# A change to a kernel

A Trainium2 kernel in raw Bass. Each change is traced through the code before it is run; then its result is given, and at the end why.

## The inputs

From the reference program:

~~~python
D_MODEL = 1024
BATCH = 1
SEQ = 256
DEPTH = 2
HEAD_DIM = 64
N_MIX_HEADS = D_MODEL // HEAD_DIM
A_Q_HEADS = N_MIX_HEADS // 2
A_KV_HEADS = 2
B_Q_HEADS = N_MIX_HEADS - A_Q_HEADS
B_KV_HEADS = 2
MIX_WIDTH = (A_Q_HEADS + B_Q_HEADS) * HEAD_DIM
QA_W = A_Q_HEADS * HEAD_DIM
KVA_W = A_KV_HEADS * HEAD_DIM
QB_W = B_Q_HEADS * HEAD_DIM
KVB_W = B_KV_HEADS * HEAD_DIM
IN_WIDTH = QA_W + 2 * KVA_W + QB_W + 2 * KVB_W
SPLITS = [QA_W, QA_W + KVA_W, QA_W + 2 * KVA_W, QA_W + 2 * KVA_W + QB_W,
          QA_W + 2 * KVA_W + QB_W + KVB_W]
BLOCK = 128
WINDOW = 128
GRID_W = 64
ROPE_THETA = 10000.0
ROPE_FREQS = HEAD_DIM // 4
PEER_HEADS = 8
PEER_NKEYS = 128
PEER_EXPERTS = PEER_NKEYS * PEER_NKEYS
PEER_DKEY = 256
PEER_TOPK = 16
PEER_CHUNK = 128
DEEPNORM_ALPHA = (2.0 * DEPTH) ** 0.25
DEEPNORM_BETA = (8.0 * DEPTH) ** -0.25
LN_EPS = 1e-5
RMS_EPS = 1e-6
NEG_INF = -1e30
DEPTH_2 = 1
CTX_LEN = 256
H_RET = 4
RET_DK = 128
RET_DV = 128
RET_W = H_RET * RET_DV
H_GDN = 4
def setup_inputs(seed=0):
    out = dict(first_inputs(seed))
    for name, value in second_inputs(seed + 1).items():
        if name != "x":
            out[name + "_2"] = value
    return out
def setup_inputs(seed=0):
    import zlib
    import numpy as np
    out = dict(_drawn_inputs(seed))
    spreads = {}
    factors = {'qn_g': 5.567,
     'kn_g': 4.302,
     'sink': 8.0,
     'gn_a_g': 3.649,
     'gn_b_g': 3.804,
     'norm_mix_post_2': 4.389,
     'norm_ffn_post_2': 6.248,
     'ret_gn_w_2': 5.081,
     'gdn_norm_w_2': 3.755}
    for name, (base, spread) in spreads.items():
        noise = np.random.default_rng([zlib.crc32(name.encode()), seed]).standard_normal(out[name].shape)
        drawn = base * np.exp(spread * noise) if base else spread * noise
        out[name] = jnp.asarray(drawn.astype(out[name].dtype))
    for name, factor in factors.items():
        out[name] = (out[name] * factor).astype(out[name].dtype)
    return out
~~~

## The kernel

This version passes the check below. Parts that the changes do not touch are left out, as marked.

~~~python
import concourse.bass as bass
from concourse import mybir
from contextlib import ExitStack
from itertools import chain
P = 128
ALU = mybir.AluOpType
ACT = mybir.ActivationFunctionType
F32 = mybir.dt.float32
U32 = mybir.dt.uint32
AX = mybir.AxisListType.X
T, D, NC_ = 256, 1024, 2
LAYERS = 2
# ... lines 13 to 16 left out
class Counts:
# ... lines 18 to 21 left out
    def put(self, name, sem, value):
        self.table[name] = (sem, value)
# ... lines 24 to 32 left out
class Engine:
    def __init__(self, e, sem, at):
        self.e, self.sem, self.at, self.n, self.seen = e, sem, at, 0, {}
    def wait_ge(self, sem, value):
        if value and self.seen.get(sem.num, 0) < value:
            self.seen[sem.num] = value
            self.e.wait_ge(sem, value)
    def done(self, ins, *names):
        ins.then_inc(self.sem, 1)
        self.n += 1
        self.tell(*names)
    def tell(self, *names):
        for name in names:
            self.at.put(name, self.sem, self.n)
class Vector(Engine):
    def tt(self, o, a, b, op, *names, chain=True):
        if chain:
            self.wait_ge(self.sem, self.n)
        self.done(self.e.tensor_tensor(o, a, b, op), *names)
    def ts(self, o, a, s1, s2, op0, op1, *names, chain=True):
        if chain:
            self.wait_ge(self.sem, self.n)
        if op1 is None:
            self.done(self.e.tensor_scalar(o, a, s1, None, op0), *names)
        else:
            self.done(self.e.tensor_scalar(o, a, s1, s2, op0, op1), *names)
# ... lines 59 to 61 left out
        self.done(self.e.scalar_tensor_tensor(out=o, in0=a, scalar=s, in1=b, op0=op0, op1=op1), *names)
# ... lines 63 to 65 left out
    def cp(self, o, a, *names):
        self.wait_ge(self.sem, self.n)
        self.done(self.e.tensor_copy(o, a), *names)
    def fill(self, o, x, *names):
        self.wait_ge(self.sem, self.n)
        self.done(self.e.memset(o, x), *names)
# ... lines 72 to 76 left out
        self.done(self.e.max(out=o, in_=a), *names)
# ... lines 78 to 83 left out
        self.done(self.e.match_replace(out=o, in_to_replace=m, in_values=a, imm_value=x), *names)
class Scalar(Engine):
    def act(self, o, a, f, *names, chain=True, **k):
        if chain:
            self.wait_ge(self.sem, self.n)
        self.done(self.e.activation(o, a, f, **k), *names)
    def cp(self, o, a, *names):
        self.act(o, a, ACT.Copy, *names)
class Gpsimd(Engine):
    def tt(self, o, a, b, op, *names):
        self.wait_ge(self.sem, self.n)
        self.done(self.e.tensor_tensor(o, a, b, op), *names)
class Tensor(Engine):
# ... lines 97 to 107 left out
    def mm(self, o, lhsT, rhs, start=True, stop=True):
        return self.e.matmul(o, lhsT, rhs, start=start, stop=stop, skip_group_check=True)
    def tr(self, o, src, ident):
        return self.e.transpose(o, src, ident)
def bc(a, axis, n):
    u = a.unsqueeze(axis)
    s = list(u.shape)
    s[axis] = n
    return u.to_broadcast(s)
def heads(a, n):
    return a.rearrange("p (h x) -> p h x", h=n)
# ... lines 119 to 133 left out
SUMS, OTHERS = ((0, 1), (2, 3)), (4, 5, 6, 7)
# ... lines 135 to 146 left out
def idle(n):
    for _ in range(n):
        yield
class Side:
    def __init__(self, x, ar, o, t, rows, convs, convs2=(), convs3=()):
        def v(name, n, form, **k):
            return ar(o[name], 1024 * n).rearrange(form, **k)
        self.x, self.tag, self.ar, self.t = x, "x" if x else "ctx", ar, t
# ... lines 155 to 162 left out
    def T(self, i, n=1):
# ... lines 164 to 168 left out
def expert_steps():
    r = []
    for i in range(8):
        r += [(8 + 2 * i, 9 + 2 * i), tuple(range(32 + 4 * i, 36 + 4 * i)), (i,)]
# ... lines 173 to 182 stand in the diff
           if 0 <= t < len(steps) for i in range(len(steps[t]))] for steps in WAVES]
PIECE_OF = [{x: n for n, x in enumerate(pieces)} for pieces in PIECES]
class MoeSide:
    def __init__(self, ar, modT, iu):
        two = lambda o, n: ar(o, n).rearrange("p (c n) -> p c n", c=2)
        self.Wt, self.sg, self.bi, self.Mk = (two(128 * i, 128) for i in range(4))
        self.g8, self.m8, self.kp = ar(512, 64), ar(576, 8), ar(584, 8)
        self.gsum, self.ssum, self.big = ar(592, 8), ar(600, 8), ar(608, 64)
        self.TW = ar(672, 256).rearrange("p (c e x) -> p c e x", c=2, x=2)
# ... lines 192 to 207 stand in the diff
    ctx = ExitStack()
    with ctx:
        def sb(name, n, dt=F32):
            return ctx.enter_context(nc.sbuf_tensor(name, [P, n], dt))
        def sem(name):
            return ctx.enter_context(nc.semaphore(name))
        y_dram = out.rearrange("(c p) n -> p c n", p=P)
        s_pe, s_dve, s_act, s_pool, s_sp = (sem(f"{x}_done") for x in ("pe", "dve", "act", "pool", "sp"))
        s_in, s_out = sem("inputs_loaded"), sem("output_stored")
        s_x0, s_cst = [sem(f"x{c}_loaded") for c in range(2)], sem("constants_loaded")
        ring_sems = [sem(f"ring{i}_loaded") for i in range(RING)]
        gath_sems = [sem(f"gather{i}_landed") for i in range(GATHERS)]
        piece_sems = [[sem(f"piece{w}_{i}_loaded") for i in range(PLACES)] for w in range(2)]
        s_post = sem("post_loaded")
# ... lines 222 to 230 stand in the diff
        ring = sb("ring", RING * 1024)
        arena = sb("arena", ARENA)
        cst = sb("cst", CONST_COLS)
        small = sb("small", 1000)
        idx_u = sb("idx_u", 256, U32)
        iu = sb("iu", 512, U32)
# ... lines 237 to 239 left out
        def tile_of(*name):
            return banks[where.get(name, 0)]
        h = h_sb[:, :].rearrange("p (c n) -> p c n", c=2)
        hT = hT_sb[:, :].rearrange("p (k t) -> p k t", k=8)
        def C(name):
            o, n = CONST_AT[name]
            return cst[:, o:o + n]
        ident = C("ident")
# ... lines 248 to 253 left out
        def ar(o, n):
            assert o + n <= ARENA
            return arena[:, o:o + n]
# ... lines 257 to 267 left out
        be = sm(16).rearrange("p (c n) -> p c n", c=2)
# ... lines 269 to 274 left out
        at = Counts()
# ... lines 276 to 304 left out
        def tensor_program(pe):
            def fresh(*name, among=range(8)):
                b, old = pe.bank(*name, among=among)
                if old:
                    pe.wait_ge(*at("out", *old))
                return b
# ... lines 311 to 325 left out
            def rows_mm(tag, xT, w, n, *ready, nk=8, woff=0, wstride=512, grain=8, among=range(8)):
                yield
                bs = [fresh(*tag, c, among=among) for c in range(2)]
# ... lines 329 to 346 left out
            def attention(l):
# ... lines 348 to 357 left out
                for i in range(3):
                    pe.wait_ge(*at("loaded", "w_in", l, i))
                    for c in range(2):
                        b = fresh("proj", l, i, c)
                        for k0 in (0, 4):
                            pe.wait_ge(*at("out", "hT", 2 * l, c, k0))
# ... lines 364 to 466 left out
            def peer(l, background):
# ... lines 468 to 475 left out
                def queries(i, c):
                    b = fresh("q", l, i, c)
                    pe.wait_ge(*at("loaded", "wq", l, i))
                    for k0 in (0, 4):
                        pe.wait_ge(*at("out", "hT", s, c, k0))
# ... lines 481 to 517 left out
                for n in range(256):
                    if n % 128 == 0:
                        two = [fresh("acc", l, n // 128, x, among=SUMS[n // 128]) for x in range(2)]
# ... lines 521 to 686 left out
            def second():
# ... lines 688 to 734 left out
            def gate_rows(tag, scr, among=range(8)):
                for i in range(2):
                    b = fresh(tag, "gate", i, among=among)
                    pe.wait_ge(*at(tag, "gate", i))
                    for j in range(4):
                        t = pe.mm(b[:, j * P:(j + 1) * P], scr[:, j * P:(j + 1) * P], ident)
                    pe.done(t, ("ps", tag, "gate", i))
                    yield
            def moe():
# ... lines 744 to 775 left out
                def shared_down():
# ... lines 777 to 779 left out
                    for c in range(2):
                        for n in range(2):
                            b = fresh("ysh", c, n, among=rest)
                            for f in range(2):
                                t = pe.mm(b[:, :], hv[:, f, c * P:(c + 1) * P],
                                          R(16, 2)[:, f * 1024 + n * 512:f * 1024 + n * 512 + 512], f == 0, f == 1)
                            pe.done(t, ("ps", "ysh", c, n))
                    pe.tell(("used", "w_sh"))
                by_rank = [fresh("by rank", x) for x in range(2)]
                pe.wait_ge(*at("permutation"))
                for c in range(2):
                    pe.wait_ge(*at("out", "RWT", c))
                    for x in range(2):
# ... lines 793 to 799 stand in the diff
                        n = P // len(rs)
                        for x, r in enumerate(rs):
                            for c in range(2):
                                t = pe.mm(b[n * x:n * x + n, 2 * col:2 * col + 2], m.OH[:, c, e, n * x:n * x + n],
                                          m.TW[:, c, r, :], c == 0, c == 1)
# ... lines 805 to 834 stand in the diff
                            for i in range(len(steps[s])):
                                pe.wait_ge(*at("loaded", "piece", wave, s, part, i))
                            for k in range(4 * part, 4 * part + 4):
                                for i in range(len(steps[s])):
                                    t = pe.mm(b[n * i:n * i + n, :], x[:, k * P + n * i:k * P + n * i + n],
                                              piece(wave, s, part, i)[:, (k % 4) * 512:(k % 4) * 512 + 512], k == 0, k == 7)
# ... lines 841 to 854 stand in the diff
                        for o in range(2):
                            for f in range(2):
                                for i in range(len(steps[s])):
                                    w = piece(wave, s, 2, i)
                                    t = pe.mm(bs[o][n * i:n * i + n, :], x[:, f * P + n * i:f * P + n * i + n],
# ... lines 860 to 865 stand in the diff
                            up(s)
                        next(more, None)
                        if s + 1 < len(steps):
                            turn(s + 1)
                        if s >= 1:
# ... lines 871 to 883 stand in the diff
                    slots_again()
                    experts(1, iter(()))
# ... lines 886 to 891 stand in the diff
                    peer(l, context_states())
                else:
                    peer(l, chain(context_rows(), conv_features(ctx_side, hcT, ctx_side.conv_blocks, 0, OTHERS)))
            second()
        def vector_program(v):
            def take(o, *name):
                v.wait_ge(*at("ps", *name))
                v.cp(o, tile_of(*name)[:, :], ("out", *name))
            def take_kt(dst, tag, c, k0):
                v.wait_ge(*at("ps", *tag, c, k0))
                v.cp(dst[:, k0:k0 + 4, c * P:(c + 1) * P],
# ... lines 903 to 926 left out
            def layer_norm_parts(s, chunks, g, b, names):
                sums, q, r = st["sum"], st["ss"], st["rs"]
# ... lines 929 to 937 left out
                part = slice(chunks[0], chunks[-1] + 1)
# ... lines 939 to 950 left out
            def attention(l):
# ... lines 952 to 963 left out
                if l:
                    v.wait_ge(*at("features stored"))
# ... lines 966 to 971 left out
                def rope(c):
                    cos, sin = C("cos1"), C("sin1")
                    ss, rs = asm[f"ss{c}"], asm[f"rs{c}"]
# ... lines 975 to 994 left out
                    x1, x2 = xv[:, :, :, 0, :], xv[:, :, :, 1, :]
# ... lines 996 to 1033 left out
                def squared(br, c):
                    m, tmp = mix[:, c, br * 512:(br + 1) * 512], ar(8192 + 2048 * (2 * c + 1 - br), 512)
                    ss, rs = (asm[f"{x}{c}"][:, 8 * br:8 * br + 8] for x in ("ms", "mr"))
# ... lines 1037 to 1039 left out
                def normed(br, c):
                    m, rs = mix[:, c, br * 512:(br + 1) * 512], asm[f"mr{c}"][:, 8 * br:8 * br + 8]
# ... lines 1042 to 1093 left out
            def peer(l, background):
                SC2, OH = ar(4096, 1024), ar(5120, 1024)
                vv, iif = ar(8224, 128), ar(8352, 128)
                tv, f1, f2, x1, x2 = (ar(8480 + 64 * i, 64) for i in range(5))
# ... lines 1098 to 1158 left out
                first = finish(0)
# ... lines 1160 to 1179 left out
            def mod_columns(g):
                v.wait_ge(*at("ps", "mod columns", g))
                pv = tile_of("mod columns", g)[:, 0:32].rearrange("p (j s) -> p j s", s=2)
                part = slice(16 * g, 16 * g + 16)
# ... lines 1184 to 1237 left out
            def conv_features(s, kinds, lane):
                cw = smalls["conv"].rearrange("p (j f) -> p j f", j=3)
                raw, cv, scr2 = s.conv_scratch(lane)
                ss, rs = (sc8[x + ("", "2", "3")[lane]][:, 0:4] for x in ("css", "crs"))
# ... lines 1242 to 1284 left out
            def gdn_chunk(s, dr, c, TT, smalls3):
# ... lines 1286 to 1312 left out
                v.wait_ge(*at(*g, "exp D"))
# ... lines 1314 to 1404 left out
            def second():
# ... lines 1406 to 1491 left out
            def gate_rows(tag, gate, gb, scr, w):
                for i in range(2):
                    for j in range(4):
                        k = 4 * i + j
                        v.cp(scr[:, j * P:(j + 1) * P], gate[:, k:k + 1].to_broadcast([P, P]), (tag, "gate", i))
                    yield
                    take(gb[:, i * 512:(i + 1) * 512], tag, "gate", i)
                v.wait_ge(*at("loaded", tag, "post"))
                v.tt(gb, gb, w, ALU.mult, (tag, "gated"))
# ... lines 1501 to 1503 left out
            def add_gated(tag, y, gb):
                for c in range(2):
                    v.wait_ge(*at(tag, "sq", c))
                    v.ts(st["rs"][:, c:c + 1], st["ss"][:, c:c + 1], 1.0 / D, 1e-6, ALU.mult, ALU.add, (tag, "var", c))
                for c in range(2):
                    v.wait_ge(*at(tag, "rstd", c))
                    v.stt(y[:, c, :], y[:, c, :], st["rs"][:, c:c + 1], gb, ALU.mult, ALU.mult)
                    v.tt(h[:, c, :], h[:, c, :], y[:, c, :], ALU.add, (tag, "h", c))
            def moe():
                m = moe_side
                ffn_gated = hT_sb[:, D:2 * D]
# ... lines 1515 to 1562 left out
                v.ts(m.Pm, m.rank, m.colm, None, ALU.is_equal, None, ("permutation",))
                for i, (rank, n) in enumerate(CAPACITIES):
# ... lines 1565 to 1567 left out
                v.cp(flag[:, 0:1], m.ssum[:, 0:1], ("over",))
                v.wait_ge(*at("ps", "by rank", 0))
                bt = [tile_of("by rank", x)[:, 0:128].rearrange("p (c e) -> p c e", c=2) for x in range(2)]
                v.cp(m.rkp, bt[0], ("out", "by rank", 0))
                v.cp(m.TW[:, :, :, 1], bt[1], ("out", "by rank", 1))
                def one_hots(chunk, first, by):
                    if chunk > 1:
                        v.wait_ge(*at("used", "onehot", 0, chunk - 2))
                    size = P // by
                    for c in range(2):
                        o = m.OH[:, c, 4 * (chunk % 2):4 * (chunk % 2) + 4, :].rearrange("p e (x s) -> p (e x) s", x=by)
# ... lines 1579 to 1594 stand in the diff
                        yield
                        if g < 2:
                            one_hots(3 * g + 1, 32 + 16 * g, 4)
# ... lines 1598 to 1613 stand in the diff
                        v.wait_ge(*(at("used", "onehot", 1, k - 8) if k > 7 else at("used", "onehot", 0, LAST_CHUNK)))
                        by = len(rs)
                        for c in range(2):
# ... lines 1617 to 1627 stand in the diff
                        v.wait_ge(*at("ps", "xT", wave, s, 0))
                        if s >= 2:
                            v.wait_ge(*at("ps", "up", wave, s - 2))
                        for j in range(4):
                            v.ts(m.XT[s % 2][:, j * P:(j + 1) * P], tile_of("xT", wave, s, 0)[:, j * P:(j + 1) * P],
                                 gs2[:, j:j + 1], m.sh2[:, j:j + 1], ALU.mult, ALU.add, ("out", "xT", wave, s, 0), chain=False)
                    def up(s):
                        g, hd = m.sgm[s % 2], m.hid[s % 2]
                        ps = tile_of("up", wave, s)
                        v.wait_ge(*at("up sigmoid", wave, s))
                        v.tt(g, g, ps[:, 0:256], ALU.mult)
                        if s >= 2:
                            v.wait_ge(*at("ps", "hT", wave, s - 2))
                        v.tt(hd, g, ps[:, 256:512], ALU.mult, ("out", "up", wave, s), ("hidden", wave, s))
                    def turn_hidden(s):
                        v.wait_ge(*at("ps", "hT", wave, s))
                        if s >= 2:
                            v.wait_ge(*at("ps", "down", wave, s - 2, 1))
# ... lines 1646 to 1658 stand in the diff
                            up(s)
                        next(more, None)
                        if s + 1 < len(steps):
                            turn(s + 1)
                        if s >= 1:
# ... lines 1664 to 1669 stand in the diff
                v.tt(m.hsh, m.ysh[:, 0, 0:512], m.ysh[:, 0, 512:1024], ALU.mult)
                v.tt(m.hsh, m.hsh, m.ysh[:, 1, 0:512], ALU.mult, ("hidden", "shared"))
                for c in range(2):
# ... lines 1673 to 1696 stand in the diff
            for l in range(LAYERS):
                attention(l)
                if l:
                    peer(l, context_states())
                else:
                    peer(l, chain(context_rows(), conv_features(ctx_side, ctx_side.conv_blocks, 0)))
            second()
        def scalar_program(a):
            def take(o, *name):
                a.wait_ge(*at("ps", *name))
                a.cp(o, tile_of(*name)[:, :], ("out", *name))
            def take_kt(dst, tag, c, k0):
                a.wait_ge(*at("ps", *tag, c, k0))
                a.cp(dst[:, k0:k0 + 4, c * P:(c + 1) * P],
# ... lines 1711 to 1739 left out
            def attention(l):
# ... lines 1741 to 1773 left out
                def modulation(*blocks):
                    if l == 0:
                        for i in blocks:
                            a.wait_ge(*at("ps", "mod", i))
                            if i >= 4:
                                a.wait_ge(*at("ps", "mod columns", i // 4 - 1))
# ... lines 1780 to 1854 left out
            def row_features(s):
                for name, i, _ in s.row_blocks:
                    yield from idle(5 if i and not s.x else 3)
                    X = s.Rk if name == "Rk" else s.Rv if name == "Rv" else s.Rq
                    for c in range(2):
                        a.wait_ge(*at("ps", s.tag, name, c))
                        a.act(X[:, c, :], tile_of(s.tag, name, c)[:, :], ACT.Copy, ("out", s.tag, name, c),
                              scale=P ** -0.5 if name == "Rk" else 1.0)
# ... lines 1863 to 1905 left out
            def gdn_chunk(s, dr, c, TT, smalls3):
# ... lines 1907 to 1911 left out
                a.wait_ge(*at(*g, "D"))
                a.act(Dm, Dm, ACT.Exp, (*g, "exp D"), scale=-1.0)
                a.wait_ge(*at("ps", *g, "kk"))
                for hd in range(4):
                    a.act(kk[:, hd * P:(hd + 1) * P], tile_of(*g, "kk")[:, hd * P:(hd + 1) * P], ACT.Copy, ("out", *g, "kk"),
                          scale=be[:, c, dr * 4 + hd:dr * 4 + hd + 1])
# ... lines 1918 to 1936 left out
            def ret_chunk(s, dr, c, qe, *before):
                g = (s.tag, "ret", dr, c)
                if s.x:
                    for name in before:
                        a.wait_ge(*at(*name))
                    for hd in range(4):
                        a.act(qe[:, hd * P:(hd + 1) * P], C("up1") if dr == 0 else C("down"), ACT.Exp, (*g, "exp"),
                              scale=rd[:, 4 * dr + hd:4 * dr + hd + 1])
# ... lines 1945 to 1965 left out
            def second():
# ... lines 1967 to 2017 left out
            def add_gated(tag, y, scr, *ready):
                a.wait_ge(*at(tag, "gated"))
                rms(tag, scr, y, st["ss"], *ready)
            def moe():
                m = moe_side
                for c in range(2):
                    a.wait_ge(*at("ps", "router", c))
                    a.act(m.sg[:, c, :], tile_of("router", c)[:, 0:64], ACT.Exp, ("router exp", c), ("out", "router", c),
                          scale=-1.0)
# ... lines 2027 to 2036 left out
                def experts(wave):
                    steps = WAVES[wave]
                    def turn(s):
                        a.wait_ge(*at("ps", "xT", wave, s, 4))
                        if s >= 2:
                            a.wait_ge(*at("ps", "up", wave, s - 2))
                        for j in range(4):
                            k = 4 + j
                            a.act(m.XT[s % 2][:, k * P:(k + 1) * P], tile_of("xT", wave, s, 4)[:, j * P:(j + 1) * P],
                                  ACT.Identity, ("out", "xT", wave, s, 4), chain=False,
                                  bias=m.sh2[:, k:k + 1], scale=gs2[:, k:k + 1])
                    def up(s):
                        if s >= 2:
                            a.wait_ge(*at("hidden", wave, s - 2))
                        a.wait_ge(*at("ps", "up", wave, s))
# ... lines 2052 to 2065 stand in the diff
                            up(s)
                        if s + 1 < len(steps):
                            turn(s + 1)
                        if s >= 1:
# ... lines 2070 to 2077 stand in the diff
                    experts(1)
# ... lines 2079 to 2085 stand in the diff
                attention(l)
                if l:
                    peer(l, context_states())
                else:
                    peer(l, chain(context_rows(), conv_features(ctx_side, ctx_side.conv_blocks, 0)))
            second()
        def gpsimd_program(g):
            mhalf = C("mhalf")
# ... lines 2094 to 2120 left out
            def peer(l, background):
                def gather(n):
# ... lines 2123 to 2129 left out
                    g.e.indirect_dma_start(
                        out=landing(n), out_offset=None, in_=d["peer_uv"],
                        in_offset=bass.IndirectOffsetOnAxis(ap=idx_u[:, n:n + 1], axis=0)).then_inc(gath_sems[i], 16)
                    counts[i] += 16
                    at.put(("landed", l, n), gath_sems[i], counts[i])
# ... lines 2135 to 2205 left out
            def second():
                s = x_side
                rsqrt_by_chunk(st["rs"], "hx")
                run(conv_features(s, s.conv_blocks, 0), chain(idle(4), rope_turns(s, "Rq", s.Rq)),
                    chain(idle(7), rope_turns(s, "Rk", s.Rk)), chain(idle(2), conv_features(s, s.conv_blocks2, 1)),
                    chain(idle(5), conv_features(s, s.conv_blocks3, 2)))
# ... lines 2212 to 2220 left out
                rsqrt_by_chunk(st["rs"], "mix")
                rsqrt_by_chunk(st["rs"], "h2")
                moe()
# ... lines 2224 to 2231 stand in the diff
                    def fetch(s):
                        g.wait_ge(*at("x stored"))
                        g.wait_ge(*at("slots", wave, 0 if wave else s // 12))
                        if s >= 4:
                            g.wait_ge(*at("ps", "xT", wave, s - 4, 4))
# ... lines 2237 to 2269 stand in the diff
                    experts(1)
                g.seen = seen
                rsqrt_by_chunk(st["rs"], "ffn")
            g.wait_ge(*at("consts"))
            for c in range(2):
                rsqrt(st["rs"][:, c:c + 1], ("var", 0, c), "rstd", 0, c)
            for l in range(LAYERS):
# ... lines 2277 to 2279 left out
                else:
                    peer(l, chain(context_rows(), conv_features(ctx_side, ctx_side.conv_blocks, 0)))
            second()
        def sync_program(sp):
            def load(o, src, sem, *names, after=()):
                for name in after:
                    sp.wait_ge(*at(*name))
                sp.e.dma_start(o, src).then_inc(sem, 16)
                counts[sem.num] = counts.get(sem.num, 0) + 16
                for name in names:
                    at.put(name, sem, counts[sem.num])
            def block(i, k, src, *names, after=(), sems=ring_sems):
                load(R(i, k)[:, 0:src.shape[-1]], src, sems[i], *names, after=after)
            def row(i, r, *names, after=()):
                block(i, 1, d["rows"][r:r + 1, :].to_broadcast([P, D]), *names, after=after)
            def rows_of(x):
                return x.rearrange("(c p) n -> p c n", p=P)
            def modulate():
                for i in range(12):
                    load(mod_place(i)[:, :], d["w_mod"][i], ring_sems[4 + 4 * (i % 2)], ("loaded", "w_mod", i),
# ... lines 2300 to 2371 left out
            block(16, 2, d["w_down_sh"], ("loaded", "w_sh"))
            block(18, 1, d["router_bias"].to_broadcast([P, 64]), ("loaded", "router bias"), after=[("mix", "gated")])
            m = moe_side
# ... lines 2375 to 2389 stand in the diff
                             after=[("ps", "shared", 1)])
                    if part == 0:
                        e[rank] = sp.e.value_load(m.expert[0:1, rank:rank + 1], min_val=0, max_val=63) if at.known else 0
                    src = d["w_down"][bass.ds(e.pop(rank), 1), :, :] if part == 2 else \
                        d["w_gu"][bass.ds(e[rank], 1), :, 2048 * part:2048 * part + 2048]
                    old = [("used", "piece", wave, *PIECES[wave][n - PLACES][0:2])] if n >= PLACES else before(n)
                    load(piece(wave, s, part, i), src.rearrange("a p n -> (a p) n"), piece_sems[wave][n % PLACES],
                         ("loaded", "piece", wave, s, part, i), after=old)
# ... lines 2398 to 2414 stand in the diff
        stand_in = StandIn()
        tensor_program(Tensor(stand_in, s_pe, at, banks, where))
# ... lines 2417 to 2420 left out
        at.known = True
# ... lines 2422 to 2432 left out
        def _(e):
            vector_program(Vector(e, s_dve, at))
# ... lines 2435 to 2441 stand in the diff
    t = {}
    i = np.arange(P)
    t["ident"] = np.eye(P)
# ... lines 2445 to 2447 left out
    t["up"] = (i[:, None] < i[None, :])
# ... lines 2449 to 2465 left out
    t["down"] = np.tile(P - i, (P, 1))
    t["col"] = i[:, None]
    t["ones"] = np.ones((P, P))
# ... lines 2469 to 2480 stand in the diff
    at, o = {}, 0
    for k, v in t.items():
        at[k] = (o, v.shape[1])
        o += v.shape[1]
    return at, o, np.ascontiguousarray(np.concatenate([v.astype(f) for v in t.values()], 1))
# ... lines 2486 to 2495 left out
def arrays_of(i):
# ... lines 2497 to 2499 left out
    rows = [a["ln_in_g"], a["ln_in_b"]]
# ... lines 2501 to 2554 left out
~~~

## The check

Each version is built for the chip and then run in the instruction-level simulator with its race detector on. The run must end, and the outputs must be finite and agree with the reference within bounds. A version can fail by a data race, a semaphore race, a deadlock, NaN or inf, wrong values, a read of memory that it has not written, or a refusal by the build. The simulator fills memory that was never written with NaN and refuses most reads of bytes that still belong to an earlier tile.

## Change 1, to the kernel above

~~~diff
--- before.py
+++ after.py
@@ -173,10 +173,10 @@
     return r + [(24 + 2 * i, 25 + 2 * i) for i in range(4)]
 STEPS = expert_steps()
 CAPACITIES = ((0, 128), (8, 64), (32, 32))
+SLOTS_AT = ((256, 280, 304), (312,))
 AGAIN = [(r,) for r in range(32)] + [(8, 9)] + [tuple(range(32 + 4 * i, 36 + 4 * i)) for i in range(8)]
 AGAIN_FROM = [128] * 8 + [64] * 24 + [192] + [32] * 8
 WAVES = (STEPS, AGAIN)
-FIRST = [[sum(len(x) for x in steps[:s]) for s in range(len(steps))] for steps in WAVES]
 LAST_CHUNK = 6
 PLACES = 13
 PIECES = [[(t, part, i) for s in range(len(steps) + 1) for t, part in ((s, 0), (s, 1), (s - 1, 2))
@@ -192,16 +192,16 @@
         self.RW, self.RWT, self.rkp = two(928, 256), two(1184, 256), two(1440, 128)
         self.Pm, self.key, self.order, self.rank, self.rev = (ar(1568 + 64 * i, 64) for i in range(5))
         self.ST = ar(1888, 128).rearrange("p (s x) -> p s x", x=2)
-        self.ig, self.iy, self.colm = ar(2016, 64), ar(2080, 72), ar(2168, 1)
+        self.ig, self.colm = ar(2016, 64), ar(2168, 1)
         self.OH = ar(2304, 2048).rearrange("p (c e s) -> p c e s", c=2, e=8)
         self.ysh = two(4352, 2048)
         self.xg = [ar(6400 + 1024 * i, 1024) for i in range(4)]
         self.XT, self.yb = ([ar(o + 1024 * i, 1024) for i in range(2)] for o in (10496, 12544))
         self.sgm, self.hid, self.hidT = ([ar(o + 256 * i, 256) for i in range(2)] for o in (14592, 15104, 15616))
         self.hsh = ar(15104, 512)
-        self.sums = [two(6400, 2048), two(8448, 2048)]
+        self.spread = [ar(16128, 256), ar(0, 256)]
         self.sh2 = modT[:, 24:32]
-        self.row_of, self.add_to = iu[:, 0:64], iu[:, 64:132]
+        self.row_of = iu[:, 0:64]
         self.digits, self.expert = iu[:, 192:256], iu[:, 256:320]
 def build(nc, d, out):
     import numpy as np
@@ -222,9 +222,7 @@
         xg_sems = [[sem(f"rows{w}_{i}_landed") for i in range(4)] for w in range(2)]
         s_gab, s_ctx = sem("gab_loaded"), sem("context_loaded")
         s_featured, s_feat = sem("features_stored"), sem("features_loaded")
-        s_x, s_tab, s_yin = sem("rows_stored"), sem("sums_started"), [sem(f"sums{c}_loaded") for c in range(2)]
-        s_y = [sem(f"rows_added{w}") for w in range(3)]
-        x_tab, y_tab = d["x_tab"], d["y_tab"]
+        s_x, x_tab = sem("rows_stored"), d["x_tab"]
         flag = ctx.enter_context(nc.sbuf_tensor("flag", [P, 1], U32))
         h_sb = sb("h", 2048)
         hT_sb = sb("hT", 2048)
@@ -793,7 +791,8 @@
                         part = slice(64 * x, 64 * x + 64)
                         t = pe.mm(by_rank[x][:, 64 * c:64 * c + 64], m.RWT[part, c, :], m.Pm[part, :])
                 pe.done(t, ("ps", "by rank", 0), ("ps", "by rank", 1))
-                rest = (1, 2, 3, 4, 5, 6, 7)
+                rest, turning = (1, 2, 3, 4, 5, 6, 7), (5, 6, 7)
+                columns = fresh("columns", among=(0,))
                 def one_hots(wave, chunk, places, columns, ranks, b):
                     pe.wait_ge(*at("onehot", wave, chunk))
                     for e, col, rs in zip(places, columns, ranks):
@@ -805,30 +804,29 @@
                     pe.done(t, ("used", "onehot", wave, chunk))
                 def slots():
                     for g in range(3):
-                        b = fresh("slots", 0, g, among=(0,))
                         by = 3 if g < 2 else 1
                         for k in range(by):
                             chunk = 3 * g + k
                             places = range(4 * (chunk % 2), 4 * (chunk % 2) + 4)
-                            one_hots(0, chunk, places, range(k, 4 * by, by), STEPS[12 * g + k:12 * g + 4 * by:by], b)
+                            one_hots(0, chunk, places, range(k, 4 * by, by), STEPS[12 * g + k:12 * g + 4 * by:by],
+                                     columns[:, SLOTS_AT[0][g]:])
                             yield
                         pe.tell(("ps", "slots", 0, g))
                         yield
                 def slots_again():
-                    b = fresh("slots", 1, 0, among=(0,))
                     for k, rs in enumerate(AGAIN):
-                        one_hots(1, k, [k % 8], [k], [rs], b)
+                        one_hots(1, k, [k % 8], [k], [rs], columns[:, SLOTS_AT[1][0]:])
                     pe.tell(("ps", "slots", 1, 0))
                 def experts(wave, more):
                     steps = WAVES[wave]
                     def turn(s):
                         for k0 in (0, 4):
-                            b = fresh("xT", wave, s, k0, among=rest)
+                            b = fresh("xT", wave, s, k0, among=turning)
                             pe.wait_ge(*at("rows", wave, s))
                             turn4(b, lambda k: m.xg[s % 4][:, k * P:(k + 1) * P], k0, "xT", wave, s, k0)
                     def up(s):
                         n, x = P // len(steps[s]), m.XT[s % 2]
-                        b = fresh("up", wave, s, among=rest)
+                        b = fresh("up", wave, s, among=turning)
                         for k0 in (0, 4):
                             pe.wait_ge(*at("out", "xT", wave, s, k0))
                         for part in range(2):
@@ -841,14 +839,15 @@
                             pe.done(t, ("used", "piece", wave, s, part))
                         pe.tell(("ps", "up", wave, s))
                     def turn_hidden(s):
-                        b = fresh("hT", wave, s, among=rest)
                         pe.wait_ge(*at("hidden", wave, s))
+                        if s >= 1:
+                            pe.wait_ge(*at("out", "hT", wave, s - 1))
                         for f in range(2):
-                            t = pe.tr(b[:, f * P:(f + 1) * P], m.hid[s % 2][:, f * P:(f + 1) * P], ident)
+                            t = pe.tr(columns[:, f * P:(f + 1) * P], m.hid[s % 2][:, f * P:(f + 1) * P], ident)
                         pe.done(t, ("ps", "hT", wave, s))
                     def down(s):
                         n, x = P // len(steps[s]), m.hidT[s % 2]
-                        bs = [fresh("down", wave, s, i, among=rest) for i in range(2)]
+                        bs = [fresh("down", wave, s, i, among=turning) for i in range(2)]
                         for i in range(len(steps[s])):
                             pe.wait_ge(*at("loaded", "piece", wave, s, 2, i))
                         pe.wait_ge(*at("out", "hT", wave, s))
@@ -860,6 +859,19 @@
                                               w[:, f * 1024 + o * 512:f * 1024 + o * 512 + 512], f == 0, f == 1)
                             pe.done(t, ("ps", "down", wave, s, o))
                         pe.tell(("used", "piece", wave, s, 2))
+                    def add(s):
+                        if s == 0 and wave == 0:
+                            for c in range(2):
+                                for o in range(2):
+                                    fresh("sums", c, o, among=(1 + 2 * c + o,))
+                        pe.wait_ge(*at("spread", wave, s))
+                        for o in range(2):
+                            pe.wait_ge(*at("out", "down", wave, s, o))
+                            for c in range(2):
+                                t = pe.mm(tile_of("sums", c, o)[:, :], m.spread[s % 2][:, c * P:(c + 1) * P],
+                                          m.yb[s % 2][:, o * 512:o * 512 + 512], s == 0 and wave == 0,
+                                          s == len(steps) - 1)
+                        pe.done(t, ("added", wave, s))
                     turn(0)
                     for s in range(len(steps) + 1):
                         if s < len(steps):
@@ -871,13 +883,14 @@
                             down(s - 1)
                         if s < len(steps):
                             turn_hidden(s)
-                more = chain(slots(), idle(7), gate_rows("ffn", ar(2304, 1024), (0,)))
+                        if s >= 1:
+                            add(s - 1)
+                more = chain(slots(), idle(7), gate_rows("ffn", ar(2304, 1024), turning))
                 advance(more, 4)
                 shared_down()
                 experts(0, more)
+                pe.tell(("first wave",))
                 pe.wait_ge(*at("over"))
-                for x in range(2):
-                    pe.wait_ge(*at("first wave", x))
                 over = pe.e.value_load(flag[0:1, 0:1], min_val=0, max_val=1)
                 first, seen = pe.n, dict(pe.seen)
                 with pe.e.If(over > 0):
@@ -886,6 +899,7 @@
                 with pe.e.Else():
                     pe.e.sem_inc(pe.sem, pe.n - first)
                 pe.seen = seen
+                pe.tell(("ps", "sums", 0), ("ps", "sums", 1))
             for l in range(LAYERS):
                 attention(l)
                 if l:
@@ -1579,16 +1593,13 @@
                         v.tt(o, bc(C("iota")[:, 0:size], 1, 4 * by), bc(m.rkp[:, c, first:first + 4 * by], 2, size),
                              ALU.is_equal, ("onehot", 0, chunk))
                 def rows(wave, g, o, n):
-                    part = slice(o, o + n)
+                    part, at0 = slice(o, o + n), SLOTS_AT[wave][g]
                     v.wait_ge(*at("ps", "slots", wave, g))
-                    v.cp(m.ST[:, part], tile_of("slots", wave, g)[:, 0:2 * n].rearrange("p (e x) -> p e x", x=2),
-                         ("out", "slots", wave, g))
+                    v.cp(m.ST[:, part], tile_of("columns")[:, at0:at0 + 2 * n].rearrange("p (e x) -> p e x", x=2))
                     x, ig = m.ST[:, part, 0], m.ig[:, part]
                     v.ts(ig, x, 0.0, 1000.0, ALU.is_equal, ALU.mult)
                     v.stt(ig, x, -1.0, ig, ALU.add, ALU.add)
-                    v.cp(m.row_of[:, part], ig)
-                    return ig
-                sr = C("slot_rows")
+                    v.cp(m.row_of[:, part], ig, ("slots", wave, g))
                 def slots():
                     for g in range(3):
                         one_hots(3 * g, 8 + 8 * g, 2)
@@ -1598,16 +1609,7 @@
                             yield
                             one_hots(3 * g + 2, 4 * g, 1)
                             yield
-                            ig = rows(0, g, 12 * g, 12).rearrange("p (a b) -> p a b", b=3)
-                            iy, r = (x.rearrange("p (a b) -> p a b", b=7)
-                                     for x in (m.iy[:, 0:28], sr[:, 28 * g:28 * g + 28]))
-                            for k, x0, x1 in ((0, 0, 2), (1, 2, 6), (2, 6, 7)):
-                                v.tt(iy[:, :, x0:x1], bc(ig[:, :, k], 2, x1 - x0), r[:, :, x0:x1], ALU.add)
-                            v.cp(m.add_to[:, 28 * g:28 * g + 28], m.iy[:, 0:28], ("slots", 0, g))
-                        else:
-                            ig = rows(0, g, 24, 4)
-                            v.tt(heads(m.iy[:, 0:8], 4), bc(ig, 2, 2), heads(sr[:, 56:64], 4), ALU.add)
-                            v.cp(m.add_to[:, 56:64], m.iy[:, 0:8], ("slots", 0, g))
+                        rows(0, g, 12 * g, 12 if g < 2 else 4)
                         yield
                 def slots_again():
                     for k, (rs, first) in enumerate(zip(AGAIN, AGAIN_FROM)):
@@ -1617,11 +1619,7 @@
                             o = m.OH[:, c, k % 8, :].rearrange("p (x s) -> p x s", x=by)
                             v.tt(o, bc(C("iota")[:, first:first + P // by], 1, by),
                                  bc(m.rkp[:, c, rs[0]:rs[0] + by], 2, P // by), ALU.is_equal, ("onehot", 1, k))
-                    ig = rows(1, 0, 0, 41)
-                    v.cp(m.iy[:, 0:32], ig[:, 0:32])
-                    v.tt(m.iy[:, 32:34], sr[:, 0:2], ig[:, 32:33].to_broadcast([P, 2]), ALU.add)
-                    v.tt(heads(m.iy[:, 34:66], 8), bc(ig[:, 33:41], 2, 4), bc(sr[:, 2:6], 1, 8), ALU.add)
-                    v.cp(m.add_to[:, 0:66], m.iy[:, 0:66], ("slots", 1, 0))
+                    rows(1, 0, 0, 41)
                 def experts(wave, more):
                     steps = WAVES[wave]
                     def turn(s):
@@ -1646,13 +1644,14 @@
                         v.cp(m.hidT[s % 2], tile_of("hT", wave, s)[:, 0:256], ("out", "hT", wave, s))
                     def down(s):
                         v.wait_ge(*at("ps", "down", wave, s, 0))
-                        if s < 2 and wave == 0:
-                            v.wait_ge(*at("zeros stored"))
                         if s >= 2:
-                            for x in range(2):
-                                v.wait_ge(*at("added", wave, s - 2, x))
-                        v.ts(m.yb[s % 2][:, 0:512], tile_of("down", wave, s, 0)[:, :], m.ST[:, s, 1:2], None,
-                             ALU.mult, None, ("out", "down", wave, s, 0))
+                            v.wait_ge(*at("added", wave, s - 2))
+                        v.cp(m.yb[s % 2][:, 0:512], tile_of("down", wave, s, 0)[:, :], ("out", "down", wave, s, 0))
+                    def spread(s):
+                        if s >= 2:
+                            v.wait_ge(*at("added", wave, s - 2))
+                        v.ts(m.spread[s % 2], C("iota")[:, 0:256], m.ig[:, s:s + 1], m.ST[:, s, 1:2],
+                             ALU.is_equal, ALU.mult, ("spread", wave, s))
                     turn(0)
                     for s in range(len(steps) + 1):
                         if s < len(steps):
@@ -1664,6 +1663,7 @@
                             down(s - 1)
                         if s < len(steps):
                             turn_hidden(s)
+                            spread(s)
                 more = chain(slots(), idle(6), ffn_gate())
                 advance(more, 4)
                 v.wait_ge(*at("out", "shared", 1))
@@ -1673,24 +1673,22 @@
                     take(m.ysh[:, c, 0:512], "ysh", c, 0)
                 experts(0, more)
                 v.wait_ge(*at("over"))
-                for x in range(2):
-                    v.wait_ge(*at("first wave", x))
+                v.wait_ge(*at("first wave"))
                 over = v.e.value_load(flag[0:1, 0:1], min_val=0, max_val=1)
                 first, seen = v.n, dict(v.seen)
                 with v.e.If(over > 0):
                     slots_again()
                     experts(1, iter(()))
-                    v.wait_ge(*at("added", 1, len(AGAIN) - 1, 0))
-                    v.fill(m.m8, 0.0)
                 with v.e.Else():
                     v.e.sem_inc(v.sem, v.n - first)
                 v.seen = seen
-                v.tell(("second wave",))
-                y0, y1 = m.sums
-                for c in range(2):
-                    v.wait_ge(*at("loaded", "sums", c))
-                    v.tt(y0[:, c, :], y0[:, c, :], y1[:, c, :], ALU.add, ("y sum", c))
-                add_gated("ffn", y0, ffn_gated)
+                for c in range(2):
+                    v.wait_ge(*at("ps", "sums", c))
+                    for o in range(2):
+                        y = m.ysh[:, c, o * 512:o * 512 + 512]
+                        v.wait_ge(*at("out", "ysh", c, o))
+                        v.tt(y, y, tile_of("sums", c, o)[:, :], ALU.add, ("y sum", c), ("out", "sums", c, o))
+                add_gated("ffn", m.ysh, ffn_gated)
             run(*(layer_norm_parts(0, (c,), R(16, 1), R(17, 1), (("ln0", 0), ("ln0", 1))) for c in range(2)))
             v.tell(("used", "ln0"))
             v.wait_ge(*at("consts"))
@@ -2052,14 +2050,9 @@
                         a.act(m.sgm[s % 2], tile_of("up", wave, s)[:, 0:256], ACT.Sigmoid, ("up sigmoid", wave, s))
                     def down(s):
                         a.wait_ge(*at("ps", "down", wave, s, 1))
-                        if s < 2 and wave == 0:
-                            a.wait_ge(*at("zeros stored"))
-                        a.wait_ge(*at("out", "slots", wave, 0 if wave else s // 12))
                         if s >= 2:
-                            for x in range(2):
-                                a.wait_ge(*at("added", wave, s - 2, x))
-                        a.act(m.yb[s % 2][:, 512:1024], tile_of("down", wave, s, 1)[:, :], ACT.Copy,
-                              ("out", "down", wave, s, 1), scale=m.ST[:, s, 1:2])
+                            a.wait_ge(*at("added", wave, s - 2))
+                        a.cp(m.yb[s % 2][:, 512:1024], tile_of("down", wave, s, 1)[:, :], ("out", "down", wave, s, 1))
                     turn(0)
                     for s in range(len(steps) + 1):
                         if s < len(steps):
@@ -2070,8 +2063,7 @@
                             down(s - 1)
                 experts(0)
                 a.wait_ge(*at("over"))
-                for x in range(2):
-                    a.wait_ge(*at("first wave", x))
+                a.wait_ge(*at("first wave"))
                 over = a.e.value_load(flag[0:1, 0:1], min_val=0, max_val=1)
                 first, seen = a.n, dict(a.seen)
                 with a.e.If(over > 0):
@@ -2079,7 +2071,7 @@
                 with a.e.Else():
                     a.e.sem_inc(a.sem, a.n - first)
                 a.seen = seen
-                add_gated("ffn", m.sums[0], ar(12544, 2048).rearrange("p (c n) -> p c n", c=2), ("y sum",))
+                add_gated("ffn", m.ysh, ar(12544, 2048).rearrange("p (c n) -> p c n", c=2), ("y sum",))
             for c in range(2):
                 squares(0, c, ar(0, 1024))
             for l in range(LAYERS):
@@ -2224,8 +2216,7 @@
             def moe():
                 m = moe_side
                 g.wait_ge(*at("h2", 1))
-                g.done(g.e.memset(ar(12544, 2048), 0.0), ("rows zero",))
-                added = [0, 0, 0]
+                g.done(g.e.memset(ar(6400, 4096), 0.0))
                 def experts(wave):
                     steps = WAVES[wave]
                     index = lambda table, n: bass.IndirectOffsetOnAxis(ap=table[:, n:n + 1], axis=0)
@@ -2237,33 +2228,12 @@
                         g.e.indirect_dma_start(out=m.xg[s % 4], out_offset=None, in_=x_tab, in_offset=index(m.row_of, s),
                                                bounds_check=T - 1, oob_is_err=False).then_inc(xg_sems[wave][s % 4], 16)
                         at.put(("rows", wave, s), xg_sems[wave][s % 4], 16 * (s // 4 + 1))
-                    def add(s):
-                        g.wait_ge(*at("tables"))
-                        for o in range(2):
-                            g.wait_ge(*at("out", "down", wave, s, o))
-                        for n in range(FIRST[wave][s], FIRST[wave][s] + len(steps[s])):
-                            i = 2 if wave else n % 2
-                            g.wait_ge(s_y[i], added[i])
-                            g.e.indirect_dma_start(out=y_tab, out_offset=index(m.add_to, n), in_=m.yb[s % 2],
-                                                   in_offset=None, bounds_check=2 * T - 1, oob_is_err=False,
-                                                   compute_op=ALU.add).then_inc(s_y[i], 16)
-                            added[i] += 16
-                        for x in range(2):
-                            i = 2 if wave else x
-                            at.put(("added", wave, s, x), s_y[i], added[i])
-                    for s in range(3):
+                    g.wait_ge(g.sem, g.n)
+                    for s in range(len(steps)):
                         fetch(s)
-                    for s in range(len(steps) + 1):
-                        if s + 3 < len(steps):
-                            fetch(s + 3)
-                        if s >= 1:
-                            add(s - 1)
                 experts(0)
-                for x in range(2):
-                    at.put(("first wave", x), s_y[x], added[x])
                 g.wait_ge(*at("over"))
-                for x in range(2):
-                    g.wait_ge(*at("first wave", x))
+                g.wait_ge(*at("first wave"))
                 over = g.e.value_load(flag[0:1, 0:1], min_val=0, max_val=1)
                 seen = dict(g.seen)
                 with g.e.If(over > 0):
@@ -2375,15 +2345,10 @@
             for c in range(2):
                 sp.wait_ge(*at("h2", c))
             load(rows_of(x_tab), ar(16384, 2048).rearrange("p (c n) -> p c n", c=2), s_x, ("x stored",))
-            load(rows_of(y_tab[T:2 * T, :]), ar(12544, 2048).rearrange("p (c n) -> p c n", c=2), s_tab,
-                 ("zeros stored",), after=[("rows zero",)])
             def weights(wave, before):
                 sp.wait_ge(*at("order"))
                 e = {}
                 for n, (s, part, i) in enumerate(PIECES[wave]):
-                    if wave == 0 and n == 9:
-                        load(rows_of(y_tab[0:T, :]), m.ysh, s_tab, ("tables",),
-                             after=[("out", "ysh", c, i) for c in range(2) for i in range(2)])
                     rank = WAVES[wave][s][i]
                     if wave == 0 and n == 20:
                         load(hT_sb[:, 0:D], d["rows"][14:15, :].to_broadcast([P, D]), s_post, ("loaded", "ffn", "post"),
@@ -2398,17 +2363,12 @@
             weights(0, lambda n: [("used", "mo", 1)] if n < 3 else [("used", "mo", 0)] if n < 6 else
                     [("ps", "shared", 1)] if n < 8 else [("used", "w_sh"), ("used", "router bias")] if n < 10 else [("x stored",)])
             sp.wait_ge(*at("over"))
-            for x in range(2):
-                sp.wait_ge(*at("first wave", x))
+            sp.wait_ge(*at("first wave"))
             over = sp.e.value_load(flag[0:1, 0:1], min_val=0, max_val=1)
             seen = dict(sp.seen)
             with sp.e.If(over > 0):
                 weights(1, lambda n: [])
             sp.seen = seen
-            for c in range(2):
-                for x in range(2):
-                    load(m.sums[x][:, c, :], y_tab[x * T + c * P:x * T + (c + 1) * P, :], s_yin[c], ("loaded", "sums", c),
-                         after=[("second wave",)])
             for c in range(2):
                 load(out[c * P:(c + 1) * P, :], h[:, c, :], s_out, ("stored",), after=[("ffn", "h", c)])
             sp.wait_ge(*at("stored"))
@@ -2435,7 +2395,7 @@
         @block.tensor
         def _(e):
             tensor_program(Tensor(e, s_pe, at, banks, where))
-TABLES = {"x_tab": (T, D), "y_tab": (2 * T, D), "ctx_tab": (P, 5 * D)}
+TABLES = {"x_tab": (T, D), "ctx_tab": (P, 5 * D)}
 def constants():
     import numpy as np
     f = np.float32
@@ -2469,12 +2429,6 @@
     t["iota"] = np.tile(np.arange(256), (P, 1))
     t["col257"] = i[:, None] + 257
     t["mhalf"] = np.full((P, 16), -0.5)
-    rows = np.full((P, 64), 1000.0)
-    for s, ranks in enumerate(STEPS):
-        for x in range(len(ranks)):
-            n, j = P // len(ranks), FIRST[0][s] + x
-            rows[n * x:n * x + n, j] = T * (j % 2)
-    t["slot_rows"] = rows
     t["rel"] = i[None, :] - i[:, None]
     t["ident2"] = i[:, None] % 64 == np.arange(64)[None, :]
     t["fold"] = i[:, None] % 32 == np.arange(2)[None, :]
~~~

### Trace

**1. Hunks in order.**
- `SLOTS_AT` is added; `FIRST`, `iy`, `sums`, `add_to`, `y_tab`, `s_tab`, `s_yin`, `s_y` and `slot_rows` go.
- `spread` is added at arena 16128 and 0, 256 wide each.
- Tensor: bank 0 becomes `columns` (slot columns and `hT`). Banks 5–7 become `turning`, now also used by the gate rows. Banks 1–4 become `sums`, fed by a new `add(s)`. `first wave` becomes a Tensor count, and Tensor's own wait on it is dropped.
- Vector: `rows` reads `columns`; `down` is a plain copy; `spread(s)` is new; the tail adds `sums` into `ysh`.
- Scalar: `down` is a plain copy, and the final squares take `m.ysh`.
- Gpsimd: the memset moves to 6400..10496; all fetches run in one loop; the accumulating scatters go.
- Sync: the `y_tab` stores and loads go.

**2. Slot columns.** Group 0 has 12 steps × 2 values, columns 256..279. Group 1 has 280..303, group 2 has 304..311, and the second wave has 41×2 = 82, 312..393. `hT` uses 0..255. All fit in 512 and are disjoint. `STEPS` has 8·3+4 = 28 entries, matching 12+12+4. Step 12g+j lands in column j of its group and in `ST`/`ig` index 12g+j, so `ig[:, s:s+1]` is the right column.

**3. Accumulation in bank 0.** Does a transpose break a slot group? Each partition slice of a slot column is two adjacent matmuls, `c == 0, c == 1`, with nothing between them. The Trainium skill's PSUM page says that a first matmul clears bits, not data. Finished columns survive the later transposes.

**4. Bank 0 collisions: Tensor slot writes against Vector reads.** At step s Tensor's `next(more)` follows `turn_hidden(s-1)`, whose result Vector may still be copying. `one_hots` first waits `at("onehot", wave, chunk)`. Vector makes that one-hot in its own step s, after its copy of `hT` s-1, and each `v.tt` waits its own count. The read is therefore complete.

**5. Bank 0: Tensor `turn_hidden` against Vector `rows`.** Four advances finish group 0. Steps 0, 1, 2 make chunks 3, 4, 5; step 3 runs `rows(0,1)`. Vector issues `up(3)`, then `rows(0,1)`, and `hidden(3)` is counted before `rows`. Can Tensor transpose into bank 0 while `rows` reads it? Before that transpose Tensor takes `up(3)`, two `xT(4)` banks and two `down(2)` banks, all from three. `bank` itself is left out; with oldest-first reuse, `down(2,1)` takes the bank of `xT(4,0)` and waits `("out","xT",0,4,0)`. Vector counts that after `rows` on one counter, so the read has completed. Step 5 with `rows(0,2)` is alike. Two distinct `down` banks could avoid that one only by taking the banks of `up(3)` and `xT(4,4)`.

**6. Rotation deadlock.** Oldest-first at step s: `up(s)` waits Scalar's `xT(s,4)`. The two `xT(s+1)` wait `down(s-2)`, evacuated in step s-1. `down(s-1,0)` waits `out up(s)`, and `down(s-1,1)` waits Vector's `turn(s+1)`. Each is issued before its consumer blocks on Tensor's later work. At step 13 the first gate row shifts this: `down(12,0)` waits the gate's take, which Vector issues in `next(more)` before its `down(12)`. `ffn_gate` is partly unseen. No cycle appears in the printed lines.

**7. `add`.** Bank 1+2c+o opens once, with `s == 0 and wave == 0`, and is shared with no other group, so later matmuls accumulate. `fresh("sums", ...)` waits for the old contents. `spread` [128, 128] against `yb` [128, 512] gives [128, 512], one bank. Tensor waits both `out down` halves and `spread`. Reuse at s ≥ 2 waits `added(s-2)` in Vector twice and in Scalar. Tensor issues that in step s-1.

**8. Values.** An empty slot gives x = 0, so `ig` is 1000-1 = 999, outside 0..255, and `spread` is 0 there. Its `yb` row must be finite: gathers skip it, but all four `xg` tiles are zeroed, and `g.wait_ge(g.sem, g.n)` orders the memset before the gathers. Stale rows are older finite rows. The routing weight moved from `yb` into `spread`; the product is the same. Two fp32 pointer scalars are legal on Vector, and `iota` is 256 wide.

**9. New places.** `spread[1]` covers `Wt` and `sg` (0..255). Those feed the routing that precedes `permutation`; Vector first writes the place in step 1. `spread[0]` ends at 16384, where the stored rows begin, and starts where `hidT` ends. The memset at 6400..10496 now comes right after `h2` 1; earlier tenants of those columns are in omitted lines. `ysh` at 4352..6400 overlaps neither `OH` nor `xg`, so it survives to the tail.

**10. Removed waits.** `zeros stored`, `tables` and Scalar's wait for `out slots` guarded only the scatters or Scalar's `ST` read, which are gone. Fetch s ≥ 4 still waits `xT` s-4, so each `xg` semaphore has one gather in flight. Wave 1 starts after `first wave`, which covers `spread`, `yb` and `xg`.

**11. Tensor's branch.** Previously Tensor waited for the scatters, which implied that its own work had ended. Now only `over` precedes `pe.e.sem_inc(pe.sem, pe.n - first)`. The Trainium skill's PSUM page says that a sequencer increment can fire while a matmul is in flight. So `first wave` on other engines could be met with `add(27)` unfinished. Is data touched? On the Else path they only raise their own counts, and Vector's next read of `sums` waits the full `pe.n`, reachable only when every matmul has counted. On the If path Tensor does no `sem_inc`. Data stays right; whether the detector objects to two kinds of increment from one engine is not shown.

**12. Tail.** `("ps","sums",c)` precedes the adds, each with one PSUM input. Scalar's scratch over `yb` waits `y sum`, after all `add` matmuls.

**13. Weighing.** No certain fault was found. The riskiest new access is `rows` in bank 0 beside `turn_hidden`, closed by the reuse wait on `xT`'s `out`. The residual risk is Tensor's early `sem_inc`, which would surface as a semaphore race; next is the earlier memset. The forecast is a pass with moderate confidence.

Verdict before the run: it passes the check (chance of passing: 62 in 100).

### Result

The version failed with a semaphore race.

~~~text
SemaphoreRace: PE (I-28716) increments semaphore 100:pe_done from 1260 to 1629 and is not ordered after SP (I-1840)'s wait for it >= 1260, which can be met by PE (I-26756) (incremented it to 1260) and also by this update: on hardware the wait may pass after either.
~~~

## Trying a fix

Step 11 found this: PE's (I-28716) is `pe.e.sem_inc(pe.sem, pe.n - first)`, taking pe_done from 1260 to 1629. SP's (I-1840) awaits `first wave`, 1260. Dropping Tensor's wait left the increment unordered after I-26756's. Tensor must await its own `first wave` count before branching.

~~~diff
--- before.py
+++ after.py
@@ -892,4 +892,5 @@
                 pe.tell(("first wave",))
                 pe.wait_ge(*at("over"))
+                pe.wait_ge(*at("first wave"))
                 over = pe.e.value_load(flag[0:1, 0:1], min_val=0, max_val=1)
                 first, seen = pe.n, dict(pe.seen)
~~~

The lump increment now follows the increment to 1260, so no wait for 1260 or less can be met by it. The awaited count comes from matmuls already issued, so no cycle arises. Vector's and Scalar's lump increments follow `first wave`, which follows `add(27)` and both last `down` copies. A second fault in the tail or the second wave, hidden until now, remains possible but looks unlikely. Chance of passing: 85 in 100.

The patched version passed the check.

The run confirms that Tensor's restored wait cures the semaphore race; the patched version was not run on a chip. It gives up no part of the change, only Tensor's chance to reach its branch while the last `add` matmuls are in flight. The message of the failed run names the increment of Tensor's `Else` path; no message shows a run of the second wave. Vector and Scalar already wait for `first wave` before their own `sem_inc`, so neither of these needs the same mending.

## Why change 1 failed

A semaphore increment that a `>=` wait did not count but that could also meet it must follow that wait or the increments it counted; that rule comes from how the detector judges such a wait. Before the change, Tensor's `first wave` wait on the scatters, which follow its last `down` matmuls, supplied the order.

On a chip the waits could open early. The printed lines show no wrong data: Vector's sums need the full count. The chip case is not run.

The trace in hindsight. Step 11 reached the very increment and the early opening, then closed with "whether the detector objects to two kinds of increment from one engine is not shown". Step 13 named the early `sem_inc` as a residual risk that "would surface as a semaphore race", yet found no certain fault, ranked `rows` in bank 0 as the riskier access and forecast a pass; that weighing was the false step. The check's own text lists a semaphore race separately from a data race, so no data consumer was needed. SP, Vector, Scalar and Gpsimd all wait for the count that the increment could also meet.

Step 11's data argument itself holds. Steps 5 and 6 assume oldest-first reuse in `bank`, which is not printed; step 5 marks that as an assumption, but step 13 then says that the reuse wait closes the access. Step 10 says that `zeros stored` guarded only the scatters or the `ST` read; it also kept `yb` from being overwritten while the zeros were being stored, and that store is gone as well. The counts in step 2 recount correctly. The patched version passed, so no second fault showed in this check.

To carry over. When a phase marker moves onto an engine's own semaphore and the same semaphore is later raised by an increment that the marker's waits do not count, check that the increment is ordered after those waits or after the increments that they count. The engine's own wait for its marker count is one way to give that order. Harmless data does not close this under a checker that reports semaphore races.
